# A change to a kernel

A Trainium2 kernel in Tile. Each change is traced through the code before it is run; then its result is given, and at the end why.

## The inputs

From the reference program:

~~~python
D_MODEL = 1024
BATCH = 1
SEQ = 1024
DEPTH = 2
N_A_LAYERS = DEPTH // 2
N_B_LAYERS = DEPTH - N_A_LAYERS
MLSTM_HEADS = 8
MLSTM_QK_DIM = D_MODEL // 2 // MLSTM_HEADS
MLSTM_V_DIM = D_MODEL // MLSTM_HEADS
MLSTM_CHUNK = 64
MLSTM_SPLITS = [MLSTM_HEADS * MLSTM_QK_DIM, MLSTM_HEADS * MLSTM_QK_DIM, MLSTM_HEADS * MLSTM_V_DIM,
                MLSTM_HEADS * MLSTM_V_DIM, MLSTM_HEADS, MLSTM_HEADS]
MLSTM_IN = sum(MLSTM_SPLITS)
FOX_HEADS = 16
FOX_HEAD_DIM = D_MODEL // FOX_HEADS
FOX_BLOCK = 128
D_FF = 2816
CONV_WIDTH = 3
EPS = 1e-6
kernel_name = 'hybrid_mlstm_fox_yoco_trunk'
_drawn_inputs = setup_inputs
def setup_inputs(seed: int = 0) -> dict:
    key = jax.random.key(seed)
    ks = jax.random.split(key, 24)
    D, H = D_MODEL, MLSTM_HEADS
    f32 = jnp.float32
    def nrm(k, shape, scale):
        return jax.random.normal(k, shape, f32) * scale
    def gain(k, shape):
        return 1.0 + 0.05 * jax.random.normal(k, shape, f32)
    x = jax.random.normal(ks[0], (BATCH, SEQ, D), f32)
    norm_mix_pre = gain(ks[1], (DEPTH, D))
    norm_mix_post = gain(ks[2], (DEPTH, D))
    norm_ffn_pre = gain(ks[3], (DEPTH, D))
    norm_ffn_post = gain(ks[4], (DEPTH, D))
    mlstm_w_in = nrm(ks[5], (N_A_LAYERS, D, MLSTM_IN), D ** -0.5)
    mlstm_b_gate = jnp.concatenate([
        nrm(ks[6], (N_A_LAYERS, H), 0.1),
        jax.random.uniform(ks[7], (N_A_LAYERS, H), f32, minval=3.0, maxval=6.0)], axis=-1)
    mlstm_norm = gain(ks[8], (N_A_LAYERS, H * MLSTM_V_DIM))
    mlstm_w_out = nrm(ks[9], (N_A_LAYERS, H * MLSTM_V_DIM, D), (H * MLSTM_V_DIM) ** -0.5)
    kv_norm = gain(ks[10], (D,))
    kv_w = nrm(ks[11], (D, 2 * D + FOX_HEADS), D ** -0.5)
    kv_b_f = jax.random.uniform(ks[12], (FOX_HEADS,), f32, minval=1.0, maxval=6.0)
    fox_w_qg = nrm(ks[13], (N_B_LAYERS, D, 2 * D), D ** -0.5)
    fox_w_out = nrm(ks[14], (N_B_LAYERS, D, D), D ** -0.5)
    ffn_w_up = nrm(ks[15], (DEPTH, D, 2 * D_FF), D ** -0.5)
    ffn_conv_w = nrm(ks[16], (DEPTH, CONV_WIDTH, 2 * D_FF), CONV_WIDTH ** -0.5)
    ffn_conv_b = nrm(ks[17], (DEPTH, 2 * D_FF), 0.02)
    ffn_w_down = nrm(ks[18], (DEPTH, D_FF, D), D_FF ** -0.5)
    return {'x': x, 'norm_mix_pre': norm_mix_pre, 'norm_mix_post': norm_mix_post,
            'norm_ffn_pre': norm_ffn_pre, 'norm_ffn_post': norm_ffn_post,
            'mlstm_w_in': mlstm_w_in, 'mlstm_b_gate': mlstm_b_gate, 'mlstm_norm': mlstm_norm,
            'mlstm_w_out': mlstm_w_out, 'kv_norm': kv_norm, 'kv_w': kv_w, 'kv_b_f': kv_b_f,
            'fox_w_qg': fox_w_qg, 'fox_w_out': fox_w_out, 'ffn_w_up': ffn_w_up,
            'ffn_conv_w': ffn_conv_w, 'ffn_conv_b': ffn_conv_b, 'ffn_w_down': ffn_w_down}
def setup_inputs(seed=0):
    import zlib
    import numpy as np
    out = dict(_drawn_inputs(seed))
    spreads = {}
    factors = {}
    for name, (base, spread) in spreads.items():
        noise = np.random.default_rng([zlib.crc32(name.encode()), seed]).standard_normal(out[name].shape)
        drawn = base * np.exp(spread * noise) if base else spread * noise
        out[name] = __import__('jax').numpy.asarray(drawn.astype(out[name].dtype))
    for name, factor in factors.items():
        out[name] = (out[name] * factor).astype(out[name].dtype)
    return out
~~~

## The kernel

This version passes the check below. Parts that the changes do not touch are left out, as marked.

~~~python
from contextlib import ExitStack
from functools import partial
import concourse.bass as bass
import concourse.tile as tile
from concourse import mybir
from concourse.masks import make_identity
from concourse._compat import with_exitstack
F32 = mybir.dt.float32
F32R = mybir.dt.float32r
BF16 = mybir.dt.bfloat16
I32 = mybir.dt.int32
AF = mybir.ActivationFunctionType
# ... lines 13 to 16 left out
P = 128
S = 1024
D = 1024
NT = S // P
ND = D // P
EPS = 1e-6
SEPS = 1e-3
# ... lines 24 to 31 stand in the diff
        self.tc = tc
        nc = self.nc = tc.nc
        self.arena = ctx.enter_context(tc.tile_pool(name="arena", bufs=1))
        c = self.const = ctx.enter_context(tc.tile_pool(name="const", bufs=1))
# ... lines 36 to 40 left out
        nc.vector.tensor_copy(self.identb, self.ident)
        self.maskb = c.tile([P, P], BF16, name="maskb")
        nc.gpsimd.memset(self.maskb, 0.0)
        nc.gpsimd.affine_select(out=self.maskb, in_=self.maskb, pattern=[[-1, P]],
# ... lines 45 to 50 stand in the diff
        self.slots = {}
        self.two = pp.tile([P, 1024], F32, name="two")
        self.b = [pp.tile([P, 512], F32, name=f"b{i}") for i in range(6)]
# ... lines 54 to 58 left out
    def f(self, i, n=1024):
        return self.slot(i, F32)[:, :n]
    def r(self, i, n=1024):
        return self.slot(i, F32R)[:, :n]
    def wide(self, *banks):
        if not banks:
            return [(self.two, 0, 1024)]
        return [(self.b[i], 512 * n, 512 * n + 512) for n, i in enumerate(banks)]
    @staticmethod
    def at(wide, c, n=512):
        for v, lo, hi in wide:
            if lo <= c < hi:
                return v[:, c - lo:c - lo + n]
    def in_order(self):
        return self.tc.manual_schedule(engines={mybir.EngineType.PE})
    def turn(self, key, items):
        n = self.count.get(key, 0)
        self.count[key] = n + 1
        return items[n % len(items)]
    def bank(self, key, banks):
        i = self.turn(key, banks)
        return self.two[:, :512] if i < 0 else self.b[i]
    def stile(self, n):
        self.nring += 1
        return self.ring[:, self.nring % 64, :n]
    def rsqrt(self, v, h, n):
        nc = self.nc
        y = self.stile(n)
        nc.vector.tensor_scalar(y.bitcast(I32), v.bitcast(I32), -0.5, GUESS, ALU.mult, ALU.add)
        t = self.stile(n)
        for _ in range(3):
            if n == 1:
                nc.vector.scalar_tensor_tensor(t, y, h, y, ALU.mult, ALU.mult)
            else:
                nc.vector.tensor_tensor(t, y, y, ALU.mult)
# ... lines 94 to 102 stand in the diff
            acc = ss if n == 0 else self.stile(1)
# ... lines 104 to 109 stand in the diff
    def split(self, hi, lo, src):
        self.nc.scalar.copy(hi, src)
        self.nc.vector.tensor_tensor(lo, src, hi, ALU.subtract)
    def transpose_split(self, h, hi, lo, banks):
        for b in range(2):
            tp = self.b[banks[b]].rearrange("p (d t) -> p d t", d=4)
            for d in range(4):
# ... lines 117 to 131 stand in the diff
            self.nc.vector.scalar_tensor_tensor(h, z, rs, g, ALU.mult, ALU.mult)
    def tail_c(self, h, t, banks):
        cols = slice(t * P, (t + 1) * P)
        self.transpose_split(h, self.xh[:, :, cols], self.xl[:, :, cols], banks)
    def bcast_row(self, tile_, row):
        self.nc.sync.dma_start(tile_, row.partition_broadcast(P))
    def load_w(self, w, ranges, gain, his, los, raws):
        nc = self.nc
        n = sum(b - a for a, b in ranges)
        nd = ND // len(his)
        wh, wl = [], []
        for j, (sh, sl, sr) in enumerate(zip(his, los, raws)):
            raw = self.f(sr, nd * n).rearrange("p (d c) -> p d c", d=nd)
            hi = self.r(sh, nd * n).rearrange("p (d c) -> p d c", d=nd)
            lo = self.r(sl, nd * n).rearrange("p (d c) -> p d c", d=nd)
            o = 0
            for a, b in ranges:
# ... lines 149 to 161 stand in the diff
    def load_rows(self, w, d, gain, sh, sl, sr):
        nc = self.nc
        hi, lo, raw = self.r(sh), self.r(sl), self.f(sr)
        nc.sync.dma_start(raw, w[d * P:(d + 1) * P, :])
        if gain is None:
            self.split(hi, lo, raw)
        else:
            g = gain[:, d:d + 1]
            nc.scalar.activation(hi, raw, AF.Copy, scale=g)
            nc.vector.scalar_tensor_tensor(lo, raw, g, hi, ALU.mult, ALU.subtract)
        return hi, lo
    def acc(self, out, terms):
        n = len(terms)
        for i, (st, mv) in enumerate(terms):
            self.nc.tensor.matmul(out, st, mv, start=i == 0, stop=i == n - 1)
    def proj_T(self, ps, w, c, n=512):
# ... lines 178 to 180 left out
                      for st, mv in ((wh, self.xh), (wh, self.xl), (wl, self.xh))])
    def proj(self, ps, t, w):
        wh, wl = w
# ... lines 184 to 190 stand in the diff
            sh, sl = self.xh[:, kk, cols], self.xl[:, kk, cols]
            for st, mv in ((sh, wh), (sh, wl), (sl, wh)):
# ... lines 193 to 198 stand in the diff
        nc.vector.scalar_tensor_tensor(e, z, -1.0, z, ALU.mult, ALU.max)
        nc.scalar.activation(e, e, AF.Exp, scale=-1.0)
        nc.vector.tensor_scalar(r, e, 2.0, None, ALU.add)
        nc.vector.reciprocal(r, r)
        nc.vector.tensor_tensor(s, e, r, ALU.mult)
        nc.vector.tensor_tensor(s2, s, s, ALU.mult)
        nc.vector.tensor_scalar(q, s2, 1.0 / 17.0, None, ALU.mult)
        for k in (15, 13, 11, 9, 7, 5, 3):
            nc.vector.scalar_tensor_tensor(q, q, 1.0 / k, s2, ALU.add, ALU.mult)
        nc.vector.scalar_tensor_tensor(q, q, 1.0, s, ALU.add, ALU.mult)
        nc.vector.tensor_scalar(z, z, 0.0, None, ALU.min)
        nc.vector.scalar_tensor_tensor(z, q, -2.0, z, ALU.mult, ALU.add)
# ... lines 211 to 217 left out
    ps = k.b[i][:, :4 * n].rearrange("p (j n) -> p j n", j=4)
# ... lines 219 to 222 left out
def mlstm(k, x, gpre, w_in, b_gate, hnorm, w_out, gpost, gnext, scr, x1, params, follow):
# ... lines 224 to 227 left out
    gb = k.f(26)
    k.bcast_row(gb, gpre)
# ... lines 230 to 234 left out
    def v_tile(gi, t, w, n=256):
        ps = k.bank(*nat)[:, :n]
        k.proj(ps, t, w)
        s, j = k.turn("ve", [(s, j) for j in range(3) for s in (6, 7)])
# ... lines 239 to 242 left out
        if gi == 0:
            nc.vector.tensor_tensor(Gi[:, t], ps[:, 256:264], bgb[:, 0:8], ALU.add)
            nc.vector.tensor_tensor(Gf[:, t], ps[:, 264:272], bgb[:, 8:16], ALU.add)
    def v_weights(gi, his, los, raws):
        r = [(1024 + gi * 256, 1280 + gi * 256)]
        if gi == 0:
            r.append((3072, 3088))
        return k.load_w(w_in, r, None, his, los, raws)
    def o_tile(gi, t, w, *ring):
        ps = k.bank(*ring)[:, :256]
        k.proj(ps, t, w)
        j = k.turn("so", range(4))
        so = k.f(24)[:, j * 256:(j + 1) * 256]
        nc.scalar.activation(so, ps, AF.Tanh, scale=0.5)
        nc.gpsimd.tensor_scalar(so, so, 0.5, 0.5, ALU.mult, ALU.add)
        nc.sync.dma_start(scr["so"][t * P:(t + 1) * P, gi * 256:(gi + 1) * 256], so)
    def o_weights(gi, his, los, raws):
        return k.load_w(w_in, [(2048 + gi * 256, 2304 + gi * 256)], None, his, los, raws)
    def rows_of(src, slot, *banks):
        ps = k.wide(*banks)
        for t in range(NT):
            nc.tensor.transpose(k.at(ps, t * P, P)[:H], src[:, t, :], k.ident)
        r = k.f(slot)[:H]
        for part, a, b in ps:
            nc.vector.tensor_copy(r[:, a:b], part[:H])
        return r
    def chunked(r):
        return r.rearrange("h (c t) -> h c t", t=P)
    w0 = None
    nat = ("nat", (4, 5, -1))
    for t in range(NT):
        xt = k.f((27, 28, 32)[t % 3])
        if t:
            nc.sync.dma_start(xt, x[t * P:(t + 1) * P, :])
        else:
            w0 = v_weights(0, (0, 1), (2, 3), (15, 29))
        h = k.f((30, 31)[t % 2])
        k.tail_b(h, xt, gb)
        k.tail_c(h, t, ((0, 1), (2, 3))[t % 2])
        if t == 2:
            params()
        if t:
            v_tile(0, t - 1, w0, 272)
    v_tile(0, NT - 1, w0, 272)
# ... lines 287 to 296 left out
    nc.vector.tensor_tensor_scan(bR, mk, lR, 0.0, ALU.mult, ALU.add)
    mR = k.f(25)[:H]
    nc.vector.tensor_tensor_scan(mR, lR, iR, 0.0, ALU.add, ALU.max)
    nc.vector.tensor_tensor(iR, iR, bR, ALU.subtract)
    nc.vector.tensor_tensor(bR, bR, mR, ALU.subtract)
# ... lines 302 to 307 left out
    nc.scalar.activation(mR, mR, AF.Exp, scale=-1.0)
    nc.vector.tensor_scalar(mR, mR, SEPS, None, ALU.mult)
    wk = mk
    nc.vector.tensor_tensor(chunked(wk), chunked(aR), Rl.unsqueeze(2).broadcast_to([H, NT, P]), ALU.add)
    nc.scalar.activation(wk, wk, AF.Exp)
    wi = lR
    nc.vector.tensor_tensor(chunked(wi), chunked(RR), mp.unsqueeze(2).broadcast_to([H, NT, P]), ALU.add)
    nc.scalar.activation(wi, wi, AF.Exp)
    nc.sync.dma_start(scr["wi"], wi)
    nc.vector.tensor_tensor(dec, Rl, mp, ALU.add)
# ... lines 318 to 331 left out
    for gi, his, los, raws in ((2, (12, 13), (17, 18), (14, 16)), (3, (0, 1), (2, 3), (15, 29))):
# ... lines 333 to 335 left out
    for p in range(4):
        sh, sl, sr = ((8, 10, 4), (9, 11, 5), (12, 17, 14), (13, 18, 16))[p]
# ... lines 338 to 348 left out
        for part, a, b in tp:
# ... lines 350 to 354 left out
    for p in range(4):
        sh, sl, sr = ((0, 2, 15), (1, 3, 29), (8, 10, 4), (9, 11, 5))[p]
# ... lines 357 to 361 left out
        for c in (0, 512):
# ... lines 363 to 366 left out
            nc.vector.scalar_tensor_tensor(qi[:, cs], ps, 0.125, wb[:, cs], ALU.mult, ALU.mult)
# ... lines 368 to 371 left out
    def loads(c):
# ... lines 373 to 388 left out
        nc.gpsimd.affine_select(out=rb, in_=rb, pattern=[[0, 8], [1, P]], compare_op=ALU.is_ge,
                                fill=NEG, base=0, channel_multiplier=-1)
        for j in range(2):
            for p in range(4):
                nc.scalar.activation(rb[:, j, p], rb[:, j, p], AF.Exp, bias=gcols[:, 0, c, 2 * p + j:2 * p + j + 1])
# ... lines 394 to 396 left out
    def scores(c, o):
        for j in range(2):
            sp = four(k.b[j])
            rows = slice(j * 64, (j + 1) * 64)
# ... lines 401 to 413 stand in the diff
            for j in range(2):
                rows = slice(j * 64, (j + 1) * 64)
                src = U[rows, j * 129:j * 129 + 129]
                dst = Cn[rows, p]
                if c:
                    nc.vector.tensor_tensor(dst, dst, src, ALU.add)
                else:
                    nc.vector.tensor_copy(dst, src)
# ... lines 422 to 428 stand in the diff
                for b in range(2):
                    p = 2 * a + b
                    out = nj[:, b * 129:b * 129 + 129]
# ... lines 432 to 437 left out
                nc.vector.tensor_scalar(den.rearrange("p (a b j) -> p j a b", a=2, j=2)[:, j, a],
                                        nj[:, 0:258].rearrange("p (b e) -> p b e", b=2)[:, :, 128], SEPS, None, ALU.mult)
# ... lines 440 to 442 left out
        nc.vector.scalar_tensor_tensor(den, den, -1.0, den, ALU.mult, ALU.max)
        nc.vector.tensor_tensor(den, den, gcols[:, 2, c], ALU.max)
        nc.vector.tensor_scalar(den, den, 1e15, None, ALU.min)
        nc.vector.tensor_tensor(den, den, den, ALU.mult)
        nc.vector.scalar_tensor_tensor(den, ssq, 1.0 / 128, den, ALU.mult, ALU.add)
        nc.vector.tensor_scalar(hd2, den, 0.5, None, ALU.mult)
        return num, k.rsqrt(den, hd2, 8)
    so, hs = k.f(23), k.f(26)
# ... lines 451 to 458 stand in the diff
        if 0 < c < NT - 1:
            gate(c + 1)
    def turn_heads(c):
        k.tail_c(hs, c, (2, 3))
    def turn_next(c):
        k.tail_c(k.f(28), c, (0, 1))
    w = []
    def out_weights(*slots):
        for ss in slots:
            w.append(k.load_rows(w_out, len(w), hn, *ss))
    def res_of(c):
        return k.f((24, 27)[c % 2])
# ... lines 471 to 481 stand in the diff
    out_weights((4, 5, 20), (6, 7, 22))
    for t in range(NT):
        o_tile(0, t, ow[0], *nat)
# ... lines 485 to 488 left out
    nxt = loads(1)
    def o2(*ts):
        for t in ts:
            o_tile(2, t, ow[2], "nat2", (-1, 5))
    def o3(*ts):
# ... lines 494 to 514 stand in the diff
        nd = numerators(1, nxt)
        heads(1, *nd)
        o3(7)
        out_weights((10, 11, 28))
        k.bcast_row(k.f(32), gpost)
        k.bcast_row(k.f(30), gnext)
        project(0, lambda: turn_heads(1))
# ... lines 522 to 538 stand in the diff
    nc = k.nc
    NF = 22
    G = 2
# ... lines 542 to 546 left out
    def cv():
        return k.f(k.turn("cv", m["C"]))
    def weights(f, part):
        col = part * NF + f
        sh, sl = m["W"][(2 * f + part) % 3]
        return k.load_w(w_up, [(col * P, (col + 1) * P)], None, (sh,), (sl,), (k.turn("raw", m["R"]),))
    us = [k.wide(2, 3), k.wide(4, 5)]
    def up(part, w, c, n):
        wh, wl = w
        cs = slice(c, c + n)
        for d in range(ND):
            for i, (st, mv) in enumerate(((wh, k.xh), (wh, k.xl), (wl, k.xh))):
                nc.tensor.matmul(k.at(us[part], c, n), st[d], mv[:, d, cs], start=d == 0 and i == 0 and c % 512 == 0,
                                 stop=d == ND - 1 and i == 2 and c + n in (512, S))
                yield
    def conv(f, part):
        col = part * NF + f
        u = us[part]
        y = cv()
        for v, a, b in u:
            nc.scalar.activation(y[:, a:b], v, AF.Identity, bias=cp[:, 3, col:col + 1], scale=cp[:, 2, col:col + 1])
        for j in (1, 2):
            for v, a, b in u:
                e = min(b + j, S)
                nc.vector.scalar_tensor_tensor(y[:, a + j:e], v[:, :e - a - j], cp[:, 2 - j, col:col + 1], y[:, a + j:e],
                                               ALU.mult, ALU.add)
        return y
    def wdown(f):
        sh, sl = m["W"][(2 * NF - 3 + f - (NF - 2)) % 3] if f >= NF - 2 else k.turn("wd", (m["D"][0:2], m["D"][2:4]))
# ... lines 576 to 589 stand in the diff
            else:
                nc.scalar.copy(yacc(t)[:, a:b], part)
# ... lines 592 to 600 stand in the diff
            if f:
                w = weights(f, part)
                for c in (0, 512):
                    for _ in up(part, w, c, 512):
                        pass
            y = conv(f, part)
            if part == 0:
                g = y
                nc.scalar.activation(g, g, AF.Gelu_apprx_tanh)
        nc.vector.tensor_tensor(y, g, y, ALU.mult)
        sh, sl = act(f)
        ah, al = k.r(sh), k.r(sl)
        k.split(ah, al, y)
        if prev is not None:
            for t in range(NT):
                down(prev, t)
            prev = None
        cur.append((ah, al, *wdown(f)))
        if len(cur) == G and f < NF - LAST:
            prev, cur = cur, []
    gpb = k.f(m["G"])
    k.bcast_row(gpb, gpost)
    def finish(t):
        res = k.f(m["C"][t % 3])
        nc.sync.dma_start(res, src[t * P:(t + 1) * P, :])
        k.tail_a(yacc(t), yacc(t), res, t, gpb, dst)
        if follow is not None:
            k.tail_b(yacc(t), res, None)
# ... lines 629 to 636 stand in the diff
            if follow is not None and t == 6:
                next(follow)
        if follow is not None:
            for x in (0, -5, 0, -6, 0, 0, -7):
                if x:
                    turn(-x)
                else:
                    next(follow)
def fox(k, kv_w, kv_b, w_qg, w_out, kv_norm, gpre, gpost, gnext, scr, src, dst, follow):
# ... lines 646 to 653 left out
    def v_weights(gi, his, los, raws):
        r = [(1024 + gi * 256, 1280 + gi * 256)]
        if gi == 0:
            r.append((2048, 2064))
        return k.load_w(kv_w, r, gains[:, 0], his, los, raws)
    def v_tile(gi, t, w, banks):
        n = 256 if gi else 272
        ps = k.bank("fnat%d" % len(banks), banks)[:, :n]
        k.proj(ps, t, w)
        s, j = k.turn("fve", ((28, 0), (30, 0), (28, 1), (30, 1)))
# ... lines 664 to 667 left out
        nc.vector.tensor_tensor(ve[:, :, 1:3], pv, ve[:, :, 0:4:3], ALU.subtract)
        nc.sync.dma_start(scr["v"][t * P:(t + 1) * P, gi * 512:(gi + 1) * 512], vf.bitcast(F32))
        if gi == 0:
            nc.vector.tensor_tensor(F[:, t], ps[:, 256:272], bfb, ALU.add)
    def v_group(gi, his, los, raws, banks, rows=()):
        w = v_weights(gi, his, los, raws)
        for t in range(NT):
            v_tile(gi, t, w, banks)
            if t % 2 and rows:
                rows.pop(0)()
    first_sets = ((4, 5), (8, 9))
    def weights(w_, col, gain):
        sh, sl = k.turn("pw", first_sets + ((8, 9), (10, 11)) * 11)
        return k.load_w(w_, [(col, col + P)], gain, (sh,), (sl,), (k.turn("pr", (6, 7)),))
    def proj(job, w):
        wh, wl = w
        outs = None
        for c in (0, 512):
            ps = k.bank("pj", (4, 5))
            cs = slice(c, c + 512)
            for d in range(ND):
                for i, (st, mv) in enumerate(((wh, k.xh), (wh, k.xl), (wl, k.xh))):
                    nc.tensor.matmul(ps, st[d], mv[:, d, cs], start=d == 0 and i == 0, stop=d == ND - 1 and i == 2)
                    if d == ND - 1 and i == 2:
                        outs = job(c, ps, outs)
                    yield
    def job_qk(p, dh, dl, scale):
        def done(c, ps, outs):
            if outs is None:
                sh, sl = k.turn("qk", ((17, 18), (12, 13)))
                outs = k.r(sh), k.r(sl)
            th, tl = outs
            cs = slice(c, c + 512)
            if scale is None:
                k.split(th[:, cs], tl[:, cs], ps)
            else:
                nc.scalar.activation(th[:, cs], ps, AF.Copy, scale=scale)
                nc.vector.scalar_tensor_tensor(tl[:, cs], ps, scale, th[:, cs], ALU.mult, ALU.subtract)
# ... lines 706 to 709 left out
        return done
    def gate():
        return k.f(32)
    def job_g(p):
        def done(c, ps, outs):
            cs = slice(c, c + 512)
            sg = gate()
            nc.scalar.activation(sg[:, cs], ps, AF.Tanh, scale=0.5)
            nc.gpsimd.tensor_scalar(sg[:, cs], sg[:, cs], 0.5, 0.5, ALU.mult, ALU.add)
        return done
    def of_k(p):
        return job_qk(p, scr["kh"], scr["kl"], None), kv_w, p * P, gains[:, 0]
    def of_q(p):
        return job_qk(p, scr["qh"], scr["ql"], 0.125), w_qg, p * P, gains[:, 1]
    def of_g(p):
        return job_g(p), w_qg, D + p * P, gains[:, 1]
    def steps(jobs):
        ahead = None
        for n, (job, w_, col, gain) in enumerate(jobs):
            w = ahead or weights(w_, col, gain)
            ahead = weights(*jobs[n + 1][1:]) if n + 1 < len(jobs) else None
            yield from proj(job, w)
    w0 = v_weights(0, (0, 1), (2, 3), (15, 29))
    yield
    for t in range(NT):
        v_tile(0, t, w0, (4, 5))
        yield
    v_group(1, (10, 11), (12, 13), (8, 9), (0, 1, -1))
    k.log_sigmoid(F.rearrange("p t h -> p (t h)"), NT * H, k.f(19))
    cps = k.wide(0, 1)
# ... lines 740 to 742 left out
    for part, a, b in cps:
        nc.vector.tensor_copy(lf[:, a:b], part[:H])
    nc.gpsimd.memset(ones, 1.0)
    nc.vector.tensor_tensor_scan(cR, ones, lf, 0.0, ALU.mult, ALU.add)
    cref = k.stile(NT)[:H]
    nc.vector.tensor_copy(cref, cR.rearrange("h (c t) -> h c t", t=P)[:, :, 0])
    def bias_row(r):
        s = k.turn("be", ((23, 25, 26), (24, 27, 32)))
        e, eh, el = k.f(s[0])[:H], k.r(s[1])[:H], k.r(s[2])[:H]
        nc.vector.tensor_scalar(e, cR, -1.0, cref[:, r:r + 1], ALU.mult, ALU.add)
        k.split(eh, el, e)
# ... lines 754 to 757 left out
    nc.gpsimd.affine_select(out=oh.rearrange("r (a t) -> r a t", a=NT), in_=oh.rearrange("r (a t) -> r a t", a=NT),
                            pattern=[[1, NT], [0, P]], compare_op=ALU.is_equal, fill=0.0, base=0, channel_multiplier=-1)
# ... lines 760 to 763 left out
    rows = [partial(bias_row, r) for r in range(NT)]
    for _ in steps([of_k(0), of_q(0)]):
        pass
# ... lines 767 to 780 left out
    def scores(h, g, i4):
        K1, K2, Q1, Q2, _ = loaded[h]
# ... lines 783 to 785 left out
        ps = k.two if g else k.b[0]
# ... lines 787 to 807 left out
    def values(h, g, j, t2):
# ... lines 809 to 811 left out
        for a, m in enumerate(t2):
            nc.tensor.matmul(O[:, i0 * P:], loaded[h][4][:, j], m, start=j == 0 and a == 0, stop=j == n - 1 and a == 1)
        if j == n - 1:
            odd = h % 2
            hi = slice(64 * odd, 64 * odd + 64)
            lo = slice(64 - 64 * odd, 128 - 64 * odd)
            gs = slice(g * 512, (g + 1) * 512)
            nc.scalar.copy(k.junk[hi], O[lo])
            nc.vector.tensor_tensor(out_of(h // 2)[hi, gs], O[hi], k.junk[hi], ALU.add)
    def out_of(p):
        return k.f((30, 31)[p % 2])
    def finish(p, g=None):
        oP, sg = out_of(p), gate()
        if p < 7:
            nc.gpsimd.tensor_tensor(oP, oP, sg, ALU.mult)
            nc.sync.dma_start(scr["o"][:, p, :], oP)
        else:
            gs = slice(g * 512, (g + 1) * 512)
            nc.gpsimd.tensor_tensor(oP[:, gs], oP[:, gs], sg[:, gs], ALU.mult)
            k.split(k.xh[:, 7, gs], k.xl[:, 7, gs], oP[:, gs])
    w = []
    def out_weights(*slots):
        for ss in slots:
            w.append(k.load_rows(w_out, len(w), None, *ss, k.turn("pr", (6, 7))))
    def gather(t):
        cs = slice(t * P, (t + 1) * P)
        ot = k.f((29, 14)[t % 2], 896).rearrange("p (q t) -> p q t", t=P)
        nc.sync.dma_start(ot, scr["o"][:, :, cs])
        k.split(k.xh[:, 0:7, cs], k.xl[:, 0:7, cs], ot)
    def y_of(t):
        return k.wide(*((4, 5), ())[t % 2])
# ... lines 843 to 892 stand in the diff
                    h, g = divmod(su, 2)
                    if si == 0:
                        budget += QUOTA[min(su // 4, 7)][su % 4]
# ... lines 896 to 903 stand in the diff
                elif kind == 1:
                    h, g = divmod(vu, 2)
                    w_ = 512 - max(vj - 4 * g, 0) * P
                    values(h, g, vj, spreads[vj][0])
# ... lines 908 to 933 stand in the diff
        k.bcast_row(gnb, gnext)
        k.out_proj(y_of(0), 0, w, 4, 7)
        k.out_proj(y_of(1), 1, w, 0, 7)
        def z_of(t):
            return k.f((21, 22)[t % 2])
        def turn(t):
            k.tail_c(z_of(t), t, (0, 1))
        for t in range(NT):
# ... lines 942 to 951 stand in the diff
                gather(t + 2)
# ... lines 953 to 962 stand in the diff
def hybrid_trunk_kernel(ctx: ExitStack, tc: tile.TileContext, x, norm_mix_pre, norm_mix_post, norm_ffn_pre,
                        norm_ffn_post, mlstm_w_in, mlstm_b_gate, mlstm_norm, mlstm_w_out, kv_norm, kv_w, kv_b_f,
                        fox_w_qg, fox_w_out, ffn_w_up, ffn_conv_w, ffn_conv_b, ffn_w_down, out):
# ... lines 966 to 971 left out
    x1 = scratch("x1", [S, D])
    x2 = scratch("x2", [S, D])
    x3 = scratch("x3", [S, D])
    ms = {"v": scratch("m_v", [S, 8, 129]), "so": scratch("m_so", [S, D]), "q": scratch("m_q", [4, P, S]),
          "qi": scratch("m_qi", [4, P, S]), "k": scratch("m_k", [4, P, S]), "kn": scratch("m_kn", [S, 4, P]),
          "R": scratch("m_R", [8, S]), "wi": scratch("m_wi", [8, S]), "dec": scratch("m_dec", [8, NT])}
    fs = {"v": scratch("f_v", [S, 16 * P]), "kh": scratch("f_kh", [D, S]), "kl": scratch("f_kl", [D, S]),
          "qh": scratch("f_qh", [D, S]), "ql": scratch("f_ql", [D, S]), "kb": scratch("f_kb", [16, 16, S]),
          "oh": scratch("f_oh", [16, S]), "o": scratch("f_o", [P, 7, S])}
    cps = []
    def params():
        for i in range(2):
            cps.append(conv_params(k, ffn_conv_w[i], ffn_conv_b[i], f"cp{i}", 21 + i, i))
    def finish(*streams):
        for g in streams:
            for _ in g:
                pass
    f1 = ffn(k, {"Y": (0, 1, 2, 3, 4, 5, 8, 9), "D": (10, 11, 12, 13), "A": (17, 18, 15, 16, 21, 22), "R": (6, 7),
# ... lines 990 to 993 left out
    f0 = ffn(k, {"Y": range(8), "D": (8, 9, 10, 11), "A": (12, 13, 17, 18, 23, 24), "R": (15, 29),
                 "W": ((14, 16), (19, 21), (20, 22)), "C": (25, 26, 31, 27, 28, 30), "G": 32},
             ffn_w_up[0], cps, 0, ffn_w_down[0], norm_ffn_post[0], x1, x2, fx)
# ... lines 997 to 1003 left out
def kernel(**inputs):
# ... lines 1005 to 1011 left out
    for name in _INS:
        a = _np.ascontiguousarray(inputs[name])
        arrays[f"in_{name}_dram"] = a
        args.append(nc.dram_tensor(f"in_{name}_dram", a.shape, _mybir.dt.from_np(a.dtype), kind="ExternalInput").ap())
    for i, (shape, dtype) in enumerate(_OUTS):
        dt = _mybir.dt.from_np(_np.dtype(dtype))
        args.append(nc.dram_tensor(f"out_{i}_dram", shape, dt, kind="ExternalOutput").ap())
# ... lines 1019 to 1023 left out
~~~

## The check

Each version is built for the chip and then run in the instruction-level simulator with its race detector on. The run must end, and the outputs must be finite and agree with the reference within bounds. A version can fail by a data race, a semaphore race, a deadlock, NaN or inf, wrong values, a read of memory that it has not written, or a refusal by the build. The simulator fills memory that was never written with NaN and refuses most reads of bytes that still belong to an earlier tile. Tile gives a tile its slot at its first write; tiles of one tag take their slots in the order in which the code first writes them, while other ready work may be reordered; a deadlock over slots is found when the kernel is built.

## Change 1, to the kernel above

~~~diff
--- before.py
+++ after.py
@@ -24,8 +24,8 @@
 NEG = -1e30
 GUESS = float(0x5f3759df - (1 << 31))
 NSLOT = 33
-LAG_S, LAG_M, LAG_N = 1700.0, 1000.0, 2.2
-QUOTA = [(33, 39, 33, 39)] * 7 + [(12, 12, 12, 12)]
+HOP = 120.0
+QUOTA = [(28, 32, 28, 32)] + [(33, 37, 33, 37)] * 6 + [(24, 24, 24, 24)]
 WIDE = {14: 1032, 31: 1032, 0: 1088, 1: 1088, 2: 1088, 3: 1088, 15: 1088, 29: 1088}
 class Core:
     def __init__(self, ctx, tc):
@@ -45,6 +45,8 @@
                                 compare_op=ALU.is_ge, fill=NEG, base=0, channel_multiplier=1)
         self.xh = c.tile([P, ND, S], F32R, name="xh")
         self.xl = c.tile([P, ND, S], F32R, name="xl")
+        self.eps = c.tile([P, 1], F32, name="eps")
+        nc.gpsimd.memset(self.eps, EPS)
         self.junk = c.tile([P, 512], F32, name="junk")
         self.ring = c.tile([P, 64, 8], F32, name="ring")
         self.nring = 0
@@ -94,9 +96,9 @@
                 nc.vector.tensor_tensor(t, t, h, ALU.mult)
             nc.vector.scalar_tensor_tensor(y, t, 1.5, y, ALU.subtract, ALU.mult)
         return y
-    def rms_scale(self, src):
+    def rms_scale(self, src, root=True):
         nc = self.nc
-        ss, v, h = (self.stile(1), self.stile(1), self.stile(1))
+        ss, h = self.stile(1), self.stile(1)
         if not isinstance(src, list):
             src = [(src, 0, D)]
         for n, (part, a, b) in enumerate(src):
@@ -104,6 +106,15 @@
             nc.scalar.activation(self.junk.bitcast(BF16)[:, a:b], part, AF.Square, accum_out=acc)
             if n:
                 nc.vector.tensor_tensor(ss, ss, acc, ALU.add)
+        if root:
+            y, t = self.stile(1), self.stile(1)
+            nc.scalar.activation(y, ss, AF.Sqrt, scale=1.0 / D, bias=self.eps)
+            nc.vector.tensor_scalar(h, ss, -0.5 / D, -0.5 * EPS, ALU.mult, ALU.add)
+            nc.vector.reciprocal(y, y)
+            nc.vector.scalar_tensor_tensor(t, y, h, y, ALU.mult, ALU.mult)
+            nc.vector.scalar_tensor_tensor(y, t, 1.5, y, ALU.add, ALU.mult)
+            return y
+        v = self.stile(1)
         nc.vector.tensor_scalar(v, ss, 1.0 / D, EPS, ALU.mult, ALU.add)
         nc.vector.tensor_scalar(h, ss, 0.5 / D, 0.5 * EPS, ALU.mult, ALU.add)
         return self.rsqrt(v, h, 1)
@@ -117,15 +128,15 @@
                 e = 4 * b + d
                 self.nc.tensor.transpose(tp[:, d], h[:, e * P:(e + 1) * P], self.ident)
             self.split(hi[:, 4 * b:4 * b + 4], lo[:, 4 * b:4 * b + 4], tp)
-    def tail_a(self, z, y, res, t, gpost, store):
+    def tail_a(self, z, y, res, t, gpost, store, root=True):
         nc = self.nc
-        rs = self.rms_scale(y)
+        rs = self.rms_scale(y, root)
         for part, a, b in y if isinstance(y, list) else [(y, 0, D)]:
             nc.vector.scalar_tensor_tensor(z[:, a:b], part, rs, gpost[:, a:b], ALU.mult, ALU.mult)
         nc.gpsimd.tensor_tensor(res, res, z, ALU.add)
         nc.gpsimd.dma_start(store[t * P:(t + 1) * P, :], res)
-    def tail_b(self, h, z, g):
-        rs = self.rms_scale(z)
+    def tail_b(self, h, z, g, root=True):
+        rs = self.rms_scale(z, root)
         if g is None:
             self.nc.scalar.activation(h, z, AF.Copy, scale=rs)
         else:
@@ -149,13 +160,9 @@
                 nc.sync.dma_start(raw[:, :, o:o + b - a],
                                   w[j * nd * P:(j + 1) * nd * P, a:b].rearrange("(d p) c -> p d c", p=P))
                 o += b - a
-            if gain is None:
-                self.split(hi, lo, raw)
-            else:
-                for d in range(nd):
-                    g = gain[:, j * nd + d:j * nd + d + 1]
-                    nc.scalar.activation(hi[:, d], raw[:, d], AF.Copy, scale=g)
-                    nc.vector.scalar_tensor_tensor(lo[:, d], raw[:, d], g, hi[:, d], ALU.mult, ALU.subtract)
+            if gain is not None:
+                nc.gpsimd.tensor_tensor(raw, raw, gain[:, j * nd:j * nd + nd].unsqueeze(2).broadcast_to([P, nd, n]), ALU.mult)
+            self.split(hi, lo, raw)
             wh += [hi[:, d] for d in range(nd)]
             wl += [lo[:, d] for d in range(nd)]
         return wh, wl
@@ -184,7 +191,7 @@
         cols = slice(t * P, (t + 1) * P)
         self.acc(ps, [(st[:, d, cols], mv[d]) for d in range(ND)
                       for st, mv in ((self.xh, wh), (self.xh, wl), (self.xl, wh))])
-    def out_proj(self, ps, t, w, k0=0, k1=8):
+    def out_steps(self, ps, t, w, k0, k1):
         cols = slice(t * P, (t + 1) * P)
         for kk in range(k0, k1):
             wh, wl = w[kk]
@@ -193,6 +200,10 @@
                 for c in (0, 512):
                     self.nc.tensor.matmul(self.at(ps, c), st, mv[:, c:c + 512],
                                           start=kk == 0 and st is sh and mv is wh, stop=kk == 7 and st is sl)
+                yield
+    def out_proj(self, ps, t, w, k0=0, k1=8):
+        for _ in self.out_steps(ps, t, w, k0, k1):
+            pass
     def log_sigmoid(self, z, n, tmp):
         nc = self.nc
         e, r, s, s2, q = (tmp[:, i * n:(i + 1) * n] for i in range(5))
@@ -401,13 +412,13 @@
             for p in range(4):
                 nc.tensor.matmul(sp[:, p], o["kc"][rows, p], o["qc"][rows, p], start=True, stop=True)
             nc.vector.tensor_tensor(pm[:, j], sp, o["rb"][:, j], ALU.mult)
-    def update(c, o):
+    def update(c, o, ps):
         if c == NT - 1:
             return
         C, Cn = Cs[c % 2], Cs[(c + 1) % 2]
-        if c:
+        if c and ps[0] == 0:
             nc.gpsimd.tensor_tensor(Cn, C, decb[:, :, c].unsqueeze(2).broadcast_to([P, 4, 129]), ALU.mult)
-        for p in range(4):
+        for p in ps:
             U = k.b[p % 2]
             nc.tensor.matmul(U[:, 0:258], o["kn"][:, p], o["vc"][:, 2 * p:2 * p + 2].rearrange("s h e -> s (h e)"),
                              start=True, stop=True)
@@ -422,7 +433,10 @@
     def numerators(c, o):
         num = {}
         den, ssq, hd2 = k.stile(8), k.stile(8), k.stile(8)
+        update(c, o, (0, 1))
         for j in range(2):
+            if j:
+                update(c, o, (2, 3))
             rows = slice(j * 64, (j + 1) * 64)
             for a in range(2):
                 nj = k.b[2 + 2 * j + a]
@@ -451,8 +465,8 @@
     def gate(c):
         nc.sync.dma_start(so, scr["so"][c * P:(c + 1) * P])
     def heads(c, num, rs):
-        for j in range(2):
-            for p in range(4):
+        for p in range(4):
+            for j in range(2):
                 hd = 2 * p + j
                 nc.vector.scalar_tensor_tensor(hs[:, hd * P:(hd + 1) * P], num[p, j][:, 0:128],
                                                rs[:, hd:hd + 1], so[:, hd * P:(hd + 1) * P], ALU.mult, ALU.mult)
@@ -471,11 +485,11 @@
     def project(c, between):
         y = k.wide() if c < NT - 1 else k.wide(4, 5)
         nc.sync.dma_start(res_of(c), x[c * P:(c + 1) * P, :])
-        k.out_proj(y, c, w, 0, 5)
+        k.out_proj(y, c, w, 0, 7)
         between()
-        k.out_proj(y, c, w, 5, 8)
-        k.tail_a(k.f(28), y, res_of(c), c, k.f(32), x1)
-        k.tail_b(k.f(28), res_of(c), k.f(30))
+        k.out_proj(y, c, w, 7, 8)
+        k.tail_a(k.f(28), y, res_of(c), c, k.f(32), x1, False)
+        k.tail_b(k.f(28), res_of(c), k.f(30), False)
     ow = [o_weights(0, (12, 13), (17, 18), (14, 16)), o_weights(1, (0, 1), (2, 3), (15, 29)),
           o_weights(2, (8, 9), (10, 11), (6, 7)), o_weights(3, (27, 28), (32, 30), (25, 26))]
     cur = loads(0)
@@ -494,21 +508,18 @@
         for t in ts:
             o_tile(3, t, ow[3], "nat3", (-1,))
     with k.in_order():
-        o2(0)
+        o2(0, 1)
         scores(0, cur)
-        o2(1)
-        update(0, cur)
         o2(2, 3, 4, 5, 6, 7)
         out_weights((8, 9, 10))
-        o3(0, 1)
+        o3(0)
         gate(0)
         nd = numerators(0, cur)
+        o3(1)
         heads(0, *nd)
         gate(1)
         scores(1, nxt)
-        o3(2)
-        update(1, nxt)
-        o3(3, 4)
+        o3(2, 3, 4)
         turn_heads(0)
         o3(5, 6)
         cur = loads(2)
@@ -522,17 +533,23 @@
         for i in range(2, NT):
             nxt = loads(i + 1) if i < NT - 1 else None
             scores(i, cur)
-            update(i, cur)
             nd = numerators(i, cur)
             heads(i, *nd)
             cur = nxt
             def between():
                 turn_heads(i)
                 turn_next(i - 2)
-            project(i - 1, between)
-        next(follow)
-        project(NT - 1, lambda: turn_next(NT - 2))
-        for _ in range(72):
+            if i < NT - 1:
+                project(i - 1, between)
+            else:
+                next(follow)
+                project(i - 1, lambda: None)
+                between()
+        for _ in range(12):
+            next(follow)
+        project(NT - 1, lambda: None)
+        turn_next(NT - 2)
+        for _ in range(84):
             next(follow)
         turn_next(NT - 1)
 def ffn(k, m, w_up, cps, layer, w_down, gpost, src, dst, follow):
@@ -576,14 +593,18 @@
         return k.load_rows(w_down, f, None, sh, sl, k.turn("raw", m["R"]))
     def act(f):
         return m["W"][(2 * NF - 1) % 3] if f == NF - 1 else k.turn("at", (m["A"][0:2], m["A"][2:4], m["A"][4:6]))
-    def down(items, t):
+    def down(items, t, part=None, ps=None):
         cs = slice(t * P, (t + 1) * P)
-        ps = k.wide(*k.turn("y", ((), (0, 1))))
+        ps = ps or k.wide(*k.turn("y", ((), (0, 1))))
         for n, (ah, al, wh, wl) in enumerate(items):
+            if part is not None and (n == len(items) - 1) != part:
+                continue
             for i, (st, mv) in enumerate(((ah, wh), (ah, wl), (al, wh))):
                 for c in (0, 512):
                     nc.tensor.matmul(k.at(ps, c), st[:, cs], mv[:, c:c + 512],
                                      start=n == 0 and i == 0, stop=n == len(items) - 1 and i == 2)
+        if part is False:
+            return ps
         for part, a, b in ps:
             if seen[t]:
                 nc.vector.tensor_tensor(yacc(t)[:, a:b], yacc(t)[:, a:b], part, ALU.add)
@@ -592,9 +613,8 @@
         seen[t] = 1
     w0 = [weights(0, part) for part in range(2)]
     yield
-    for c, n in ((0, 512), (512, 256), (768, 256)):
-        for part in range(2):
-            yield from up(part, w0[part], c, n)
+    for part, c, n in ((0, 0, 512), (0, 512, 256), (1, 0, 512), (1, 512, 256), (0, 768, 256), (1, 768, 256)):
+        yield from up(part, w0[part], c, n)
     prev, cur = None, []
     for f in range(NF):
         for part in range(2):
@@ -629,8 +649,12 @@
     def turn(t):
         k.tail_c(yacc(t), t, (2, 3))
     with k.in_order():
+        early = [down(cur, t, False) for t in range(2)]
         for t in range(NT):
-            down(cur, t)
+            if t < 2:
+                down(cur, t, True, early[t])
+            else:
+                down(cur, t)
             finish(t)
             if follow is not None and t >= 3:
                 turn(t - 3)
@@ -843,50 +867,56 @@
     def closing():
         out_weights((12, 13), (17, 18), (8, 9), (10, 11))
         gather(0)
-        gather(1)
         for n in range(4):
-            k.out_proj(y_of(0), 0, w, n, n + 1)
-            yield
+            yield from k.out_steps(y_of(0), 0, w, n, n + 1)
     COL = 1 / 2.4
     jobs = []
     for p in range(8):
-        jobs += ([of_k(p + 1), of_q(p + 1)] if p < 7 else []) + [of_g(p)]
+        jobs += ([of_k(p + 1), of_q(p + 1)] if p < 7 else []) + ([of_g(p - 1)] if p else [])
+    jobs.append(of_g(7))
     fill = steps(jobs)
     NFILL = 48 * len(jobs)
     close = closing()
     loaded = {0: load(0), 1: load(1)}
-    now, budget, filled = 0.0, 0, 0
+    now, budget, filled, done = 0.0, 0, 0, 0
+    busy = {"dve": 0.0, "act": 0.0, "pool": 0.0}
     free = [0.0, 0.0]
     tfree = [0.0, 0.0]
     ofree = 0.0
     pready = {}
     su, si, vu, tj, vj = 0, 0, 0, 0, 0
     spreads = {}
+    def use(eng, ready, ns):
+        busy[eng] = max(busy[eng], ready + HOP) + ns
+        return busy[eng]
+    def filler():
+        nonlocal filled, budget, now
+        next(fill)
+        filled += 1
+        budget -= 1
+        now += 512 * COL
+        if filled % 24 == 0:
+            use("dve", use("act", now, 500), 600)
+        if filled % 48 == 20:
+            use("dve", use("act", now, 1040), 1130)
     with k.in_order():
-        while vu < 32:
+        while vu < 32 or filled < NFILL:
             c = []
             if su < 32 and su <= vu + 1 and su // 2 in loaded:
                 c.append((free[su % 2], 0))
             if vu < su:
                 nj = 4 * (vu % 2) + 4
                 if vj < tj:
-                    r = spreads[vj][1] + LAG_S
+                    r = spreads[vj][1]
                     c.append((max(r, ofree) if vj == 0 else r, 1))
                 if tj < nj and tj - vj < 3:
                     c.append((max(pready[vu], tfree[tj % 2]), 2))
             ready = [x for x in c if x[0] <= now]
-            if not ready and budget > 0 and filled < NFILL:
-                next(fill)
-                filled += 1
-                budget -= 1
-                now += 512 * COL
-            elif not ready and filled == NFILL and vu >= 30 and next(close, 1) is None:
-                now += 6 * 512 * COL
+            if not ready and (budget > 0 or not c) and filled < NFILL:
+                filler()
+            elif not ready and filled == NFILL and su >= 30 and next(close, 1) is None:
+                now += 2 * 512 * COL
             else:
-                if not c:
-                    next(fill)
-                    filled += 1
-                    continue
                 r, kind = min(ready, key=lambda x: x[1]) if ready else min(c)
                 now = max(now, r)
                 if kind == 0:
@@ -896,8 +926,8 @@
                     scores(h, g, si)
                     n = (4 * g + si + 1) * P
                     now += 2 * n * COL + 53
-                    free[g] = now + LAG_M + n * LAG_N
-                    pready[su] = free[g] + 300 + n * 1.0
+                    free[g] = use("act", use("dve", now, 60 + n * 1.04), 280 + n * 0.84) + HOP
+                    pready[su] = use("pool", use("dve", free[g], 80), 60 + n * 1.2) + HOP
                     si += 1
                     if si == 4:
                         su, si = su + 1, 0
@@ -908,26 +938,29 @@
                     now += 2 * w_ * COL
                     vj += 1
                     if vj == nj:
-                        ofree = now + 1500
-                        if h == 15:
-                            finish(7, g)
-                        elif h % 2 and g:
-                            assert filled >= 144 * (h // 2 + 1)
-                            finish(h // 2)
+                        ofree = use("dve", use("act", now, 500), 600) + HOP
                         vu, tj, vj = vu + 1, 0, 0
                 else:
                     h, g = divmod(vu, 2)
                     w_ = 512 - max(tj - 4 * g, 0) * P
                     t2 = spread(g, tj)
                     now += 2 * w_ * COL
-                    spreads[tj] = (t2, now)
-                    tfree[tj % 2] = now + LAG_S
+                    hi_ = use("act", now, 60 + 0.84 * w_) + HOP
+                    lo_ = use("dve", hi_, 70 + 1.04 * w_) + HOP
+                    spreads[tj] = (t2, max(hi_, lo_ - w_ * COL))
+                    tfree[tj % 2] = lo_
                     tj += 1
             for h in range(2, 16):
-                if h not in loaded and vu > 2 * (h - 2) + 1 and (h % 2 or filled >= 144 * (h // 2) - 48):
+                if h not in loaded and vu > 2 * (h - 2) + 1 and (h % 2 or filled >= 144 * (h // 2) - (48 if h == 2 else 96)):
                     loaded[h] = load(h)
+            while done < 7 and vu > 4 * done + 3 and filled >= 144 * done + 240:
+                finish(done)
+                done += 1
+        for g in range(2):
+            finish(7, g)
         for _ in close:
             pass
+        gather(1)
         out_weights((0, 1), (2, 3), (4, 5), (15, 16))
         gpb, gnb = k.f(23), k.f(24)
         k.bcast_row(gpb, gpost)
@@ -942,10 +975,13 @@
             res = k.f((19, 20)[t % 2])
             nc.sync.dma_start(res, src[t * P:(t + 1) * P])
             y = y_of(t)
-            if t > 1:
-                k.out_proj(y, t, w, 0, 3)
+            if t > 2:
+                k.out_proj(y, t, w, 0, 4)
                 turn(t - 2)
-                k.out_proj(y, t, w, 3, 8)
+                k.out_proj(y, t, w, 4, 8)
+            elif t == 2:
+                k.out_proj(y, t, w)
+                turn(0)
             else:
                 k.out_proj(y, t, w, 7, 8)
             if t + 2 < NT:
@@ -953,10 +989,10 @@
             k.tail_a(z_of(t), y, res, t, gpb, dst)
             k.tail_b(z_of(t), res, gnb)
         next(follow)
-        for _ in range(16):
+        for _ in range(12):
             next(follow)
         turn(6)
-        for _ in range(62):
+        for _ in range(84):
             next(follow)
         turn(7)
 @with_exitstack
~~~

### Trace

1. The diff, in order.
 - Constants: LAG_* go, HOP arrives, QUOTA changes.
 - Core gains `eps` [P,1]. `rms_scale` gains a Sqrt path, and `root` is passed through tail_a/tail_b.
 - `load_w` scales `raw` on GpSimd before one split.
 - `out_steps` is `out_proj` as a generator.
 - mLSTM: `update(c, o, ps)` moves inside `numerators` (banks b0/b1 against b2..b5). The heads order changes, `project` cuts at 7, and the last trips and follow counts are reordered around slot 28.
 - FFN: `down` can run in two parts, the `up` order changes, and two early partials go into `two` and b0/b1.
 - Fox: the gate jobs move one pair later. A new schedule model calls `finish(done)` by a `filled` threshold, and `gather(1)` moves later. The tail's interleave and follow counts change.

2. Sqrt path. `eps` is memset before use. With v = ss/D + EPS, y = 1/sqrt(v) and `h` = -0.5·v, so t = y·h·y ≈ -0.5 and y = (t + 1.5)·y. This is one Newton step with the right sign. The Trainium skill's ScalarE page advises a Sqrt ACTIVATE with VectorE's reciprocal in place of Rsqrt, which is this pair. Values agree.

3. `load_w`. `raw` is written by the DMAs over all of `[P, nd, n]`, then multiplied in place by a [P,nd] gain broadcast over n. All operands are SBUF, which GpSimd may access. hi = copy(raw) and lo = raw - hi, so the sum is still the scaled weight.

4. `update` inside `numerators`. For c = 1, ps = (0,1) does the GpSimd product Cn = C·dec over all four p and then adds p = 0, 1. ps = (2,3) skips the product because `ps[0] == 0` is false, and adds p = 2, 3. For c = 0 each half copies its own p. For c = 7 it returns. U is b0/b1, while nj is `k.b[2 + 2 * j + a]`, b2..b5. Could Cn overwrite the C that is being read? `Cs[c % 2]` and `Cs[(c + 1) % 2]` differ. Closed. Could loads(2) take kn from `update(1, nxt)`, which is now later? The earlier loop already called loads(i+1) before update(i), so two chunks of kn coexist. Closed by that call order.

5. Slot 28 at the end of mlstm. `project(c)` ends with `k.tail_a(k.f(28), ...)` and `k.tail_b(k.f(28), res_of(c), ...)`, leaving the next layer's normalised row c in slot 28. `turn_next(c)` transposes `k.f(28)` into xh/xl column block c. Middle trip i = 4: project(3) runs out_proj, then between() runs turn_next(2) on h2, and only then is h3 written. Correct.
 Last trip i = 7: slot 28 holds h5 from project(5). The code runs `project(i - 1, lambda: None)`, that is project(6), whose tails overwrite slot 28 with z6 and then h6. Then `between()` runs turn_heads(7) and `turn_next(5)`, which reads h6. Next, project(7) writes h7 and `turn_next(NT - 2)` reads h7 for block 6.
 Could `k.f(28)` give separate storage on each call? The slot lines are left out, but tail_b's write and turn_next's read are separate `k.f(28)` calls that must share data for any row to be right. So rows 640..895 of the first FFN's input are wrong, though finite.

6. Follow counts for `up`. One next reaches the first yield, then 12 + 84 = 96 steps follow. The four first entries (0,0,512), (0,512,256), (1,0,512), (1,512,256) are 24 steps each, 96 in all, touching columns 0..767. Columns from 768 come after turn_next(7) in code order. The start flag needs c % 512 == 0, so c = 768 does not clear bank bits again. Per the PSUM page, its first matmul finds bits cleared by c = 512 and overwrites. Closed.

7. FFN `down`. early[0] and early[1] take `two` and (0,1), and turn(t) uses (2,3). The False part issues all but the last item, with start at n == 0. The True part issues only the last, which carries stop. t = 2 takes `two` again after yacc(0) was evacuated in code order. With a single item, the False part issues nothing and the True part starts. Closed.

8. Fox job count. p = 0 gives k1, q1 (2 jobs). p = 1..6 give k, q and g(p-1) (3 each, 18). p = 7 gives g6, and then g7 is appended. Total 22 jobs. `proj` yields 2·8·3 = 48 times per job, so NFILL = 1056. Completion points: g0 at 96 + 144 = 240, g1 at 384, g5 at 960, g6 at 1008, g7 at 1056.

9. `finish(done)` thresholds: `filled >= 144 * done + 240`. done = 0: 240, which matches g0. done = 3: 672, which matches g3. done = 5: 960, which matches g5. done = 6: 864 + 240 = 1104.
 Can `filled` reach 1104? Only `filler()` increments it, and its one call is guarded by `filled < NFILL`, so the largest value is 1056. The `while done < 7` condition therefore stays false at done = 6 for every schedule. After the loop only `finish(7, g)` is called. So finish(6) is never emitted.

10. Consequence. `finish(p)` for p < 7 is the visible writer of `scr["o"][:, p, :]`, through `nc.sync.dma_start(scr["o"][:, p, :], oP)`. Slice 6 of `f_o` [P,7,S] has no visible writer. `gather(t)` reads `scr["o"][:, :, cs]`, all seven slices, into slot 29 or 14, and splits them into xh[:, 0:7] and xl. DRAM that was never written holds NaN here, so block 6 of xh is NaN. `out_proj` then contracts over kk = 6 and makes every column of every token NaN. The old loop called `finish(h // 2)` for h = 13 as well, which is where the write was lost.

11. Other Fox places. finish(7, g) runs after filled = 1056, so g7 is in `gate()`. `y_of(0)` covers kk 0..3 in closing and 4..6 later. t = 2 runs all of kk, t > 2 is split 4/8, and t < 2 finishes with kk = 7. `gather(1)` precedes out_proj(1). c is empty only when vu == 32 or a head waits for a load, and filler then runs. Nothing further is found.

12. Weighing. Two faults hold on every schedule: the stale slot 28 (finite, seen only by comparison) and the missing finish(6). The second puts NaN from unwritten DRAM into xh and on to the output, and that stops the run before values are compared. The unwritten read itself could be reported as such, but the DRAM is NaN-filled, so the NaN is the likelier sign. The forecast is NaN.

Verdict before the run: it produces NaN or inf (chance of passing: 3 in 100).

### Result

The version produced NaN or inf.

~~~text
NonfiniteError: f_o_110 has 16384 nan elements, 14.285714285714285%
~~~

## Trying a fix

Steps 9 and 10 found it: 16384 is 128 × 128, one seventh of `gather`'s 128 × 7 × 128 read of `f_o`, so slice 6. The repair must emit `finish(6)` at 1008, before `g7` fills `gate()`, guard `out_of`'s reuse, and mend step 5's slot 28.

~~~diff
--- before.py
+++ after.py
@@ -544,10 +544,9 @@
             else:
                 next(follow)
-                project(i - 1, lambda: None)
-                between()
+                project(i - 1, lambda: turn_next(i - 2))
+                turn_heads(i)
         for _ in range(12):
             next(follow)
-        project(NT - 1, lambda: None)
-        turn_next(NT - 2)
+        project(NT - 1, lambda: turn_next(NT - 2))
         for _ in range(84):
             next(follow)
@@ -905,5 +904,5 @@
             if su < 32 and su <= vu + 1 and su // 2 in loaded:
                 c.append((free[su % 2], 0))
-            if vu < su:
+            if vu < su and done >= vu // 4 - 1:
                 nj = 4 * (vu % 2) + 4
                 if vj < tj:
@@ -954,5 +953,5 @@
                 if h not in loaded and vu > 2 * (h - 2) + 1 and (h % 2 or filled >= 144 * (h // 2) - (48 if h == 2 else 96)):
                     loaded[h] = load(h)
-            while done < 7 and vu > 4 * done + 3 and filled >= 144 * done + 240:
+            while done < 7 and vu > 4 * done + 3 and filled >= min(144 * done + 240, NFILL - 48):
                 finish(done)
                 done += 1
~~~

Quotas and head loads keep `filled` at most 1008 until `su` = 30 starts, when `vu` is at least 29, so `finish(6)` precedes the gate's overwrite at 1032. A unit's values now wait until pair p - 2 has left `out_of`; an empty `c` still runs `filler`. Rows 5 and 6 leave slot 28 before the next tail. The risk is a further fault in left-out slot use, previously hidden by NaN. A pass is likely. Chance of passing: 80 in 100.

The patched version passed the check.

The run confirms that `finish(6)` is issued in time and that the outputs agree; it was a simulator run, not one on a chip. The patch cures the fault. The guard on a unit's values may be more order than this schedule needs: no run tested it, or either slot 28 hunk, alone. The patch gives up issuing a unit's spreads and values before `finish` of the pair two earlier, while scores may still run up to `su <= vu + 1`; it also gives up the placing of `turn_next` for rows 5 and 6 after the next `project`.

## Why change 1 failed

The case turns on a threshold above the counter's ceiling: `finish(done)` is issued only when `filled >= 144 * done + 240`, a test that the change brought in and that its last index cannot meet. Before, `finish(h // 2)` was called directly after head 13's last values, with `assert filled >= 144 * (h // 2 + 1)`, which asks 1008 there: the moment gate 6 is complete. A chip would be harmed too: by the code, slice 6 would hold whatever the DRAM held, and all outputs contract over it.

The trace in hindsight. Steps 8 and 9 decided it, and their counts hold; step 10 followed the fault to `f_o`. Step 12 says that it "puts NaN from unwritten DRAM into xh and on to the output": the message stops at the read of `f_o` itself, so neither xh, which step 10 also has filled with NaN, nor the output was reached. The forecast of NaN was right.

Step 5's slot 28 fault lies before Fox in the code, but its values were never compared, since the run stopped at `f_o`. The patched version turns rows 5 and 6 before the next tails overwrite the slot; no run showed that fault by itself. Steps 4 and 5 rested partly on left-out `loads` and `slot` lines.

Step 11 passes over the reuse of `out_of(p % 2)`: the even head of pair p + 2 may load at 144p + 192, which is 48 steps before `finish(p)` becomes due for p up to 5. Whether the schedule ever overwrote the slot early was not shown.

To carry over. When emission of a step moves from a direct call to a threshold on a counter, evaluate the threshold for the last index against the counter's largest value, and check that every slice read later still gets its write.
